# A change to a kernel

A Trainium2 kernel in raw Bass. Each change is traced through the code before it is run; then its result is given, and at the end why.

## The inputs

From the reference program:

~~~python
D_MODEL = 1024
BATCH = 1
SEQ = 2048
DEPTH = 1
MIX_WIDTH = D_MODEL
GROUP_WIDTH = MIX_WIDTH // 4
ATTN_HEADS = 4
ATTN_QK_DIM = GROUP_WIDTH // ATTN_HEADS // 2
ATTN_V_DIM = 2 * ATTN_QK_DIM
Q_BLOCK = 128
CONF_KERNEL = 31
SHORT_KERNEL = 3
POOL_WINDOWS = (2, 4, 8, 16)
POOL_GROUPS = len(POOL_WINDOWS)
POOL_GROUP_DIM = GROUP_WIDTH // POOL_GROUPS
D_FF = 4 * D_MODEL
EPS = 1e-6
N_MOD = 6
A_QK = ATTN_HEADS * 2 * ATTN_QK_DIM
A_V = ATTN_HEADS * ATTN_V_DIM
B_IN = 2 * GROUP_WIDTH
C_IN = 3 * GROUP_WIDTH
D_IN = GROUP_WIDTH
IN_WIDTH = 2 * A_QK + A_V + B_IN + C_IN + D_IN
IN_SPLITS = (A_QK, 2 * A_QK, 2 * A_QK + A_V, 2 * A_QK + A_V + B_IN, 2 * A_QK + A_V + B_IN + C_IN)
kernel_name = 'hybrid_parallel_headgroup_adaln_trunk'
_drawn_inputs = setup_inputs
def setup_inputs(seed: int = 0) -> dict:
    key = jax.random.key(seed)
    ks = jax.random.split(key, 24)
    f32 = jnp.float32
    nrm = lambda k, shape, sd: jax.random.normal(k, shape, f32) * sd
    L = DEPTH
    return {
        'x': nrm(ks[0], (BATCH, SEQ, D_MODEL), 1.0),
        'c': nrm(ks[1], (BATCH, D_MODEL), 1.0),
        'w_ada': nrm(ks[2], (L, D_MODEL, N_MOD * D_MODEL), D_MODEL ** -0.5),
        'b_ada': nrm(ks[3], (L, N_MOD * D_MODEL), 0.02),
        'norm1_g': 1.0 + nrm(ks[4], (L, D_MODEL), 0.02),
        'norm2_g': 1.0 + nrm(ks[5], (L, D_MODEL), 0.02),
        'w_in': nrm(ks[6], (L, D_MODEL, IN_WIDTH), D_MODEL ** -0.5),
        'w_out': nrm(ks[7], (L, MIX_WIDTH, D_MODEL), MIX_WIDTH ** -0.5),
        'q_norm_g': 1.0 + nrm(ks[8], (L, ATTN_QK_DIM), 0.02),
        'k_norm_g': 1.0 + nrm(ks[9], (L, ATTN_QK_DIM), 0.02),
        'lam_params': nrm(ks[10], (L, 4, ATTN_QK_DIM), 0.1),
        'attn_sub_g': 1.0 + nrm(ks[11], (L, ATTN_V_DIM), 0.02),
        'conf_dw_w': nrm(ks[12], (L, CONF_KERNEL, GROUP_WIDTH), CONF_KERNEL ** -0.5),
        'conf_dw_b': nrm(ks[13], (L, GROUP_WIDTH), 0.02),
        'conf_ln_g': 1.0 + nrm(ks[14], (L, GROUP_WIDTH), 0.02),
        'conf_ln_b': nrm(ks[15], (L, GROUP_WIDTH), 0.02),
        'short_conv_w': nrm(ks[16], (L, SHORT_KERNEL, GROUP_WIDTH), SHORT_KERNEL ** -0.5),
        'pool_w': nrm(ks[17], (L, POOL_GROUPS, POOL_GROUP_DIM, POOL_GROUP_DIM), POOL_GROUP_DIM ** -0.5),
        'pool_scale': 1.0 + nrm(ks[18], (L, GROUP_WIDTH), 0.1),
        'w_ff1': nrm(ks[19], (L, D_MODEL, D_FF), D_MODEL ** -0.5),
        'w_ff2': nrm(ks[20], (L, D_FF, D_MODEL), D_FF ** -0.5),
    }
def setup_inputs(seed=0):
    import zlib
    import numpy as np
    out = dict(_drawn_inputs(seed))
    spreads = {}
    factors = {'norm1_g': 3.268,
     'norm2_g': 14.17,
     'q_norm_g': 23.894,
     'k_norm_g': 22.683,
     'lam_params': 8.0,
     'attn_sub_g': 64.0,
     'conf_dw_b': 64.0,
     'conf_ln_g': 64.0,
     'conf_ln_b': 64.0,
     'pool_scale': 8.0}
    for name, (base, spread) in spreads.items():
        noise = np.random.default_rng([zlib.crc32(name.encode()), seed]).standard_normal(out[name].shape)
        drawn = base * np.exp(spread * noise) if base else spread * noise
        out[name] = __import__('jax').numpy.asarray(drawn.astype(out[name].dtype))
    for name, factor in factors.items():
        out[name] = (out[name] * factor).astype(out[name].dtype)
    return out
~~~

## The kernel

This version passes the check below. Parts that the changes do not touch are left out, as marked.

~~~python
from contextlib import ExitStack
import concourse.bass as bass
from concourse import mybir
F32 = mybir.dt.float32
F32R = mybir.dt.float32r
I32 = mybir.dt.int32
ROOT_BITS = 0x5F3759DF
ALU = mybir.AluOpType
ACT = mybir.ActivationFunctionType
AX = mybir.AxisListType
P = 128
SEQ = 2048
D = 1024
DC = D // P
NT = SEQ // P
HALF = SEQ // 2
HT = HALF // P
BLK = 512
NB = HALF // BLK
GW = 256
GC = GW // P
# ... lines 22 to 27 left out
TAPS = 31
STAPS = 3
POOL_HALO = 16
NEG = -1.0e30
SHARED = (6, 10)
def shared_taps(b):
# ... lines 34 to 40 stand in the diff
KC_OUT = 4
FG = D_FF // GW
PLAIN = 2
FAST = FG - PLAIN
BROADCASTS = 7
R_C, R_B, R_N1, R_N2 = 0, 8, 56, 64
R_DWB, R_LNG, R_LNB, R_PSC, R_END1 = 72, 74, 76, 78, 80
R_DWW, R_SW, R_END2 = 0, 62, 68
# ... lines 49 to 59 stand in the diff
                out += [(kind, h, c, b) for c in range(GC)]
    return out
LN_ROWS = {2: (0, 0, 0), 4: (0, 0, 1)}
LN_COLS = {("gate", 1): (0, 1, 0), ("val", 1): (0, 1, 1), ("bg", 0): (1, 0, 0), ("bg", 1): (1, 0, 1)}
# ... lines 64 to 94 left out
def running(counts):
    out = [0]
    for n in counts:
        out.append(out[-1] + n)
# ... lines 99 to 104 left out
AT_POS = {x: n for n, x in enumerate(AT_ITEMS)}
# ... lines 106 to 114 left out
def trunk(nc, x, c, w_ada, b_ada, norm1_g, norm2_g, w_in, w_out, q_norm_g, k_norm_g, lam_params,
# ... lines 116 to 118 left out
    with ctx:
# ... lines 120 to 125 left out
        qkv_d = nc.dram_tensor("qkv_scratch", (SEQ, 3 * GW), F32).ap()
# ... lines 127 to 159 left out
        conf = sb("conf", 154, [P, GC, TAPS - 1 + HALF])
# ... lines 161 to 165 left out
        ln_sq = [sb(f"ln_sq{h}", k, [P, GC, BLK]) for h, k in enumerate((170.5, 142))]
        ln_sig = [[sb(f"ln_sig{h}{cc}", k, [P, BLK]) for cc, k in enumerate(ks)]
                  for h, ks in enumerate(((174.5, 170.5), (146, 142)))]
        ln_rs = [sb(f"ln_rs{h}", k, [P, BLK]) for h, k in enumerate((176.5, 148))]
        stage = [sb(f"stage{s}", 179 + 2 * s, [P, BLK]) for s in range(2)]
        ud = sb("ud", 183, [P, GC, POOL_HALO + BLK])
# ... lines 172 to 185 left out
        att = sb("att", 150, [P, 8, GW])
        scores_x = [sb(f"scores_x{m}", 142 + 16 * m, [P, SEQ]) for m in range(2)]
        v_sb = sb("v_sb", 166, [P, NT, GW])
# ... lines 189 to 191 left out
        qk_in = [sb(f"qk_in{s}", 199 + 2 * s, [P, 2, GW]) for s in range(2)]
# ... lines 193 to 218 left out
        plain_hi = sb("plain_hi", 196, [P, DC, GW], F32R)
# ... lines 220 to 246 left out
        proj_ready = sem("proj_ready")
# ... lines 248 to 283 left out
        OUTS = projections()
        OUT_NO = {o: n for n, o in enumerate(OUTS)}
        def bank(o):
            return psum[:, (0, 2, 4, 5)[o % RING], :]
# ... lines 288 to 315 left out
        def ln_bank(h, b, s):
            if (h, b) == (1, 1):
                return at_bank(AT_POS["ln", 1, 1]) if s else psum[:, 2 * (SC_NO[LN_STEP] % 2), :]
            return bank(OUT_NO["ln", h, b, s])
        def ln_summed(h, b, s):
            if (h, b) == (1, 1):
                return (at_mm, AT_POS["ln", 1, 1] + 1) if s else (sc_mm, SC_NO[LN_STEP] + 1)
            return proj_ready, OUT_NO["ln", h, b, s] + 1
# ... lines 324 to 327 left out
        def released(o):
            kind, h, a, b = OUTS[o]
            if kind == "qk":
                return qn_ready, h * HT + a + 1
            if kind == "v":
                return v_ready, h * HT // 2 + a // 2 + 1
            if kind == "ln":
                return ln_read(h, a, b)
            n = chan_no(h, a, b)
            if kind in ("gate", "cg"):
                return gated_ready, n + h * NB * GC + (NB * GC if kind == "cg" else 0) + 1
            return {"ud": ud_ready, "pool": poolout_ready, "val": conf_ready, "xc": prod_ready,
                    "bg": short_ready}[kind], n + 1
# ... lines 341 to 345 left out
        x_v = x.rearrange("a (t p) d -> p (a t) d", p=P)
        out_v = out.rearrange("a (t p) d -> p (a t) d", p=P)
        qkv_v = qkv_d.rearrange("(t p) d -> p t d", p=P)
# ... lines 349 to 363 stand in the diff
            return v_turn(h, t) % 2
        def stores_before_qk(n):
            return qk_turn(n) // 2
# ... lines 367 to 380 left out
        def wo_no(hc, i):
            return 2 * NI + hc * KC_OUT + i
# ... lines 383 to 420 left out
        def _(sp):
# ... lines 422 to 437 left out
            def load_w_in(w):
                if w >= 3:
                    raw_free(w)
                c0 = ITEMS[w % NI][1]
                sp.dma_start(by_k8(w_raw_in(w)), w_in_v[:, :, c0:c0 + GW]).then_inc(w_in_loaded(w)[0], 16)
# ... lines 443 to 467 left out
            def store_qk(n):
                sp.wait_ge(qk_ready, n + 1)
                s = slot_of_qk(n)
                sp.dma_start(qkv_v[:, n, 0:2 * GW], qkv_out[s][:, :]).then_inc(qkv_st[s], 16)
            def store_v(h, t):
                s = slot_of_v(h, t)
                sp.wait_ge(v_ready, h * HT // 2 + t // 2 + 1)
                sp.dma_start(qkv_v[:, h * HT + t:h * HT + t + 2, 2 * GW:3 * GW],
                             qkv_out[s][:, :].rearrange("p (t d) -> p t d", t=2)).then_inc(qkv_st[s], 16)
# ... lines 477 to 487 left out
            def load_qk(i):
                if i >= 2:
# ... lines 490 to 499 stand in the diff
                    n = h * HT + t
                    if t == 0:
                        load_w_in(w0 + 2)
# ... lines 503 to 517 stand in the diff
                load_ada(h, 6)
# ... lines 519 to 524 stand in the diff
                if h:
                    store_ln(0, 1)
                if h == 0:
                    load_w_in(NI)
                store_mixer(h, 6, poolout_ready)
                if h == 0:
                    load_w_in(NI + 1)
# ... lines 532 to 545 left out
            sp.wait_ge(proj_ready, len(OUTS))
            sp.wait_ge(mod2_ready, 2)
            sp.wait_ge(h_ready, NT)
            def load_w_out(hc, i):
                if hc == 0 and i == 0:
                    raw_free(2 * NI)
# ... lines 552 to 561 left out
            sp.wait_ge(tap_added, SHARED_NO[2])
            sp.dma_start(v_sb[:, :, :], qkv_v[:, :, 2 * GW:3 * GW]).then_inc(v_ld, 16)
# ... lines 564 to 603 left out
            for hc in range(2):
                if hc:
                    for s in range(2):
                        sp.wait_ge(attt_st[s], 32)
                    for i, done in enumerate((2, 3, 5)):
# ... lines 609 to 621 left out
                for t in range(HT):
                    n = hc * HT + t
                    if n == 2:
                        sp.wait_ge(wlo_ready, 2 * NI + KC_OUT)
# ... lines 626 to 629 left out
                    if t == 2:
                        sp.dma_start(by_k8(w_raw[:, :]), w_ff1_v[:, :, 0:GW]).then_inc(w1p_ld, 16)
                def load_w1(g):
                    for kb, done in enumerate((5, 7)):
# ... lines 634 to 637 left out
                        sp.dma_start(w1_full[:, 4 * kb:4 * kb + 4, :],
                                     w_ff1_v[:, 4 * kb:4 * kb + 4, bass.ds(g * GW, GW)]).then_inc(w1_ld[kb], 16)
# ... lines 640 to 643 left out
                for g in range(1, PLAIN):
                    sp.wait_ge(mix_ready, HT * (hc + 1))
                    sp.dma_start(w1_full[:, :, :], w_ff1_v[:, :, g * GW:(g + 1) * GW]).then_inc(w1p_ld, 16)
# ... lines 647 to 659 left out
        def _(pool):
# ... lines 661 to 672 left out
            pool.memset(ones_mean[:, :], 1.0 / GW)
# ... lines 674 to 683 left out
            def windows(n, cc):
# ... lines 685 to 688 left out
                u = ud[:, cc, :]
                link(pool.tensor_tensor(out=win_a[:, 1:end], in0=u[:, 1:end], in1=u[:, 0:end - 1], op=ALU.add))
                last = pool.tensor_tensor(out=win_b[:, 3:end], in0=win_a[:, 3:end], in1=win_a[:, 1:end - 2], op=ALU.add)
                if cc:
                    link(last)
                    link(pool.tensor_tensor(out=win_a[:, 7:end], in0=win_b[:, 7:end], in1=win_b[:, 3:end - 4], op=ALU.add))
                    last = pool.tensor_tensor(out=win_b[:, 15:end], in0=win_a[:, 15:end], in1=win_a[:, 7:end - 8], op=ALU.add)
                last.then_inc(win_ready, 1)
# ... lines 697 to 704 left out
            def add_taps(b, first, last):
                for n in range(first, last):
                    j, cc = shared_taps(b)[GC + n]
                    n += SHARED_NO[b]
                    pool.wait_ge(tap_ready, n + 1)
                    pool.wait_ge(tap_first, GC * (b + 1))
                    if n >= GC:
                        pool.wait_ge(tap_added, n - GC + 1)
                    y = acc[:, cc, b * BLK:(b + 1) * BLK]
                    pool.tensor_tensor(out=y, in0=y, in1=tap[n % 4][:, :], op=ALU.add).then_inc(tap_added, 1)
            def modulation(h, k):
                if k:
# ... lines 717 to 719 left out
                    for n, acc_k in enumerate(mod_sums(h)):
                        last = pool.tensor_tensor(out=acc_k, in0=acc_k, in1=ada[:, n * D:(n + 1) * D], op=ALU.add)
                    last.then_inc(ada_used, 1)
                    pool.wait_ge(ada_used, h * DC + k + 1)
            for h in range(2):
# ... lines 725 to 727 left out
                        modulation(h, t // 2)
                modulation(h, 4)
                if h:
# ... lines 731 to 736 stand in the diff
                    if b == 0:
# ... lines 738 to 744 stand in the diff
            def split_tail(n, a):
                pool.wait_ge(split_hi, 2 * n + a + 1)
                hi, lo = heads_tails(a)
# ... lines 748 to 793 left out
        def _(act):
            A = nc.scalar.activation
            def w_in_head(w):
# ... lines 797 to 799 left out
                A(w_hi[w % 3][:, :], w_raw_in(w), ACT.Copy).then_inc(whi_ready, 1)
# ... lines 801 to 804 left out
            def modulate(n, tmp, gain, shift):
# ... lines 806 to 808 left out
                for k in range(DC):
                    last = A(tmp[:, k, :], ps_t[n // NT][:, k, :], ACT.Identity, scale=gain[:, k:k + 1], bias=shift[:, k:k + 1])
                last.then_inc(hmod_ready, 1)
            def h_head(n, tmp):
                act.wait_ge(hmod_ready, n + 1)
                t = n % HT
                A(h_hi[:, :, t * P:(t + 1) * P], tmp[:, :, :], ACT.Copy).then_inc(hhi_ready, 1)
# ... lines 816 to 820 left out
            A(ident_r[:, :], ident[:, :], ACT.Copy)
            A(mask_r[:, :], h_tmp[:, 0, :], ACT.Copy).then_inc(act_chain, 1)
            act.wait_ge(tab_t, 1)
            A(col1[:, :], psum[:, 0, 0:R_END1], ACT.Copy).then_inc(tab_col, 1)
            A(col2[:, :], psum[:, 1, 0:R_END2], ACT.Copy).then_inc(tab_col, 1)
# ... lines 826 to 837 left out
            def qk_square(n):
                o = OUT_NO["qk", n // HT, n % HT, 0]
                act.wait_ge(proj_ready, o + 1)
                if n:
                    act.wait_ge(qss_ready, n)
                A(qk_sq[:, :], bank(o), ACT.Square).then_inc(qsq_ready, 1)
# ... lines 844 to 848 left out
            def begin_sum(b):
                act.wait_ge(conf_ready, NB * GC + GC * (b + 1))
                act.wait_ge(ln_st[b], 16)
                for j, cc in shared_taps(b)[:GC]:
                    A(acc[:, cc, b * BLK:(b + 1) * BLK], conf[:, cc, b * BLK + j:b * BLK + j + BLK], ACT.Copy,
                      scale=col2[:, R_DWW + GC * j + cc:R_DWW + GC * j + cc + 1]).then_inc(tap_first, 1)
            def make_taps(b, first, last):
                for n in range(first, last):
                    j, cc = shared_taps(b)[GC + n]
                    n += SHARED_NO[b]
                    if n >= 4:
                        act.wait_ge(tap_added, n - 3)
                    A(tap[n % 4][:, :], conf[:, cc, b * BLK + j:b * BLK + j + BLK], ACT.Copy,
                      scale=col2[:, R_DWW + GC * j + cc:R_DWW + GC * j + cc + 1]).then_inc(tap_ready, 1)
            def move_conv(h, b):
                act.wait_ge(conv_ready, NB * h + b + 1)
                for cc in range(GC):
                    last = A(acc[:, cc, b * BLK:(b + 1) * BLK], conv_bank(cc), ACT.Copy)
                last.then_inc(conv_moved, 1)
# ... lines 868 to 888 left out
            def each_block(kind, h, evacuate, middle=lambda: None):
                for b in range(NB):
                    if b:
                        middle()
                    for cc in range(GC):
                        o = OUT_NO[kind, h, cc, b]
                        act.wait_ge(proj_ready, o + 1)
                        evacuate(o, cc, b, chan_no(h, cc, b))
            def to_ud(o, cc, b, n):
                if n >= GC:
                    act.wait_ge(halo_saved, n - GC + 1)
                A(ud[:, cc, POOL_HALO:], bank(o), ACT.Copy).then_inc(ud_ready, 1)
            def to_gated(func):
                def evacuate(o, cc, b, n):
                    A(gated[:, cc, b * BLK:(b + 1) * BLK], bank(o), func).then_inc(gated_ready, 1)
                return evacuate
            def to_pool_stage(o, cc, b, n):
                if n >= 2:
                    act.wait_ge(stage_st[n % 2], 16 * stores_of_stage(n, False))
                A(stage[n % 2][:, :], bank(o), ACT.Copy, scale=col1[:, R_PSC + cc:R_PSC + cc + 1]).then_inc(poolout_ready, 1)
                if n >= NB * GC:
                    last = SHARED_NO[2] - SHARED_NO[1] + n - 2 * NB * GC
                    make_taps(1, last, last + 1)
            def scale_ada(h, k):
# ... lines 913 to 917 left out
                for n, acc_k in enumerate(mod_sums(h)):
                    w = ada[:, n * D:(n + 1) * D]
                    ins = A(w if k else acc_k, w, ACT.Copy, scale=silu_c[:, k:k + 1])
# ... lines 921 to 924 left out
            def copy_v(h, t):
                o, s = OUT_NO["v", h, t, 0], slot_of_v(h, t)
                act.wait_ge(proj_ready, o + 1)
                if stores_before_v(h, t):
                    act.wait_ge(qkv_st[s], 16 * stores_before_v(h, t))
                A(qkv_out[s][:, :], bank(o), ACT.Copy).then_inc(v_ready, 1)
            for h in range(2):
                w0 = h * NI
                for t in range(HT):
# ... lines 934 to 938 left out
                    if n + 2 + h < NT:
                        rms_root(n + 2 + h)
                    if t:
# ... lines 942 to 949 stand in the diff
                        w_in_head(w0 + 3)
                    if t % 2:
                        scale_ada(h, t // 2)
                    if h and t == 2:
                        ln_square(0, 0)
                    if h and t == 4:
# ... lines 956 to 962 stand in the diff
                    act.wait_ge(prod_ready, NB * GC * h)
                    ln_silu(0, 0)
                each_block("gate", h, to_gated(ACT.Sigmoid), lambda: w_in_head(w0 + 4))
                w_in_head(w0 + 5)
# ... lines 967 to 969 left out
                    ln_root(0, 1)
                scale_ada(h, 6)
# ... lines 972 to 978 stand in the diff
                    if h:
                        ln_silu(0, 1)
                each_block("ud", h, to_ud, middle)
                w_in_head(w0 + 8)
                act.wait_ge(conf_ready, NB * GC * (h + 1))
                each_block("cg", h, to_gated(ACT.Copy))
                if h == 0:
# ... lines 986 to 992 stand in the diff
                if h == 0:
                    w_in_head(NI + 1)
                    for n in (HT, HT + 1):
                        modulate(n, h_tmp, gain1, shift1)
                        if n == HT:
                            act.wait_ge(proj_ready, OUT_NO["bg", 0, GC - 1, 0] + 1)
# ... lines 999 to 1001 left out
            def split_head(n, a):
# ... lines 1003 to 1008 left out
                A(hi, src, ACT.Copy).then_inc(split_hi, 1)
            def read_turn(x):
                kind, i, f = x
                n = AT_POS[x]
                if kind == "ln":
# ... lines 1014 to 1017 left out
                if kind == "stack":
# ... lines 1019 to 1021 left out
                elif kind == "att":
# ... lines 1023 to 1030 left out
                A(dst, src, ACT.Copy).then_inc(at_read, 1)
# ... lines 1032 to 1043 left out
            def wo_head(hc, i, before=None):
# ... lines 1045 to 1048 left out
                A(by_k4(hi) if hc == 0 and i > 1 else hi, wo_raw(hc, i), ACT.Copy).then_inc(whi_ready, 1)
            def mix_head(n):
                act.wait_ge(mix_ld[n % 2], 16 * (n // 2 + 1))
                t = n % HT
                A(h_hi[:, :, t * P:(t + 1) * P], mix_in[n % 2][:, :, :], ACT.Copy).then_inc(mixhi_ready, 1)
# ... lines 1054 to 1059 left out
            act.wait_ge(proj_ready, len(OUTS))
            for x in at_items(-1):
                read_turn(x)
            for u in range(STEPS):
# ... lines 1064 to 1073 left out
                for n, x in enumerate(items[:early]):
# ... lines 1075 to 1081 left out
                for n, x in enumerate(items[early:]):
# ... lines 1083 to 1090 left out
            for hc in range(2):
                n0 = hc * HT
                for t in range(HT):
# ... lines 1094 to 1096 left out
                    if hc == 0 and t == 1:
                        for f in range(GC):
                            act.wait_ge(last_mm, f + 1)
                            A(att_t_last[:, f, :], psum[:, 2 + f, :], ACT.Copy).then_inc(last_read, 1)
                    if t == HT - 1:
                        act.wait_ge(w1p_ld, 16 * (PLAIN * hc + 1))
                        act.wait_ge(wo_part, 2 * hc + 1)
                        A(w_hi[2][:, :], w_raw[:, :], ACT.Copy).then_inc(w1p_hi, 1)
# ... lines 1105 to 1112 left out
                def w2_head(g):
                    act.wait_ge(w2_folded, g + (FG * hc + 1))
                    A(w_hi[3][:, :], w_full[3][:, :], ACT.Copy).then_inc(w2_hi, 1)
                def u_head(g, n, j, b):
                    act.wait_ge(sq_ready, 4 * g + (4 * FG * hc + n))
                    A(u_hi[j][b][:, :], u_full[j][b][:, :], ACT.Copy).then_inc(uhi_ready, 1)
                def plain_head(g):
                    act.wait_ge(w1p_ld, 16 * (PLAIN * hc + g + 1))
                    A(plain_hi[:, :, :], w1_full[:, :, :], ACT.Copy).then_inc(w1p_hi, 1)
                def comb_head(i, step):
                    act.wait_ge(t_summed, 4 * hc + step)
                    hi, low, full = combined(i)
                    A(hi, full, ACT.Copy).then_inc(t_hi, 1)
# ... lines 1126 to 1135 left out
                def w1_head(g, i, ready):
                    act.wait_ge(*ready)
                    hi, low, full = weights(i)
                    A(hi, full, ACT.Copy).then_inc(w1_hi_ready, 1)
# ... lines 1140 to 1148 left out
                def plain(g):
                    def relu(f):
# ... lines 1151 to 1153 left out
                        bank = ((2, 3) if g == 0 else (1, 3))[f % 2]
                        A(u_full[f % 2][f // 2][:, :], psum[:, bank, :], ACT.Relu).then_inc(relu_ready, 1)
# ... lines 1156 to 1177 left out
                def fast(g):
                    n = fast_no(g)
                    act.wait_ge(fast_mm, 7 * n + 1)
                    A(psum[:, 1, :], psum[:, 0, :], ACT.Copy).then_inc(seeded, 1)
                    w1_head(g, 5, (w1_sum[3], n + 1))
                    act.wait_ge(fast_mm, 7 * n + 2)
                    A(u_part[:, :], psum[:, 2, :], ACT.Copy).then_inc(copied, 1)
                    w1_head(g, 6, (w1_sum[0], n + 1))
                    act.wait_ge(fast_mm, 7 * n + 3)
                    A(psum[:, 3, :], psum[:, 1, :], ACT.Copy).then_inc(reseeded, 1)
# ... lines 1188 to 1211 left out
        def _(dve):
# ... lines 1213 to 1251 left out
            def w_in_tail(w):
                dve.wait_ge(whi_ready, w + 1)
                V.tensor_tensor(out=w_lo[w % 3][:, :], in0=w_raw_in(w), in1=f32(w_hi[w % 3][:, :]),
                                op=ALU.subtract).then_inc(wlo_ready, 1)
# ... lines 1256 to 1326 left out
            def conv_taps(h):
                for b in range(NB):
                    marks = []
                    dve.wait_ge(conf_ready, NB * GC * h + GC * (b + 1))
                    taps = TAPS - (SHARED[b] if h else 0)
                    for j in range(taps):
                        for cc in range(GC):
# ... lines 1334 to 1342 left out
                            if h == 0 and j == taps - 1 and cc == GC - 1:
                                ins.then_inc(conv_ready, 1)
                            else:
                                marks.append(mark(ins))
                            yield
                    if h:
                        dve.wait_ge(tap_added, SHARED_NO[b + 1])
# ... lines 1350 to 1357 left out
                link(V.tensor_copy(conf[:, :, 0:TAPS - 1], conf[:, :, HALF:HALF + TAPS - 1]))
            def pump(taps, n):
                for _ in range(n):
                    next(taps, None)
# ... lines 1362 to 1383 left out
            def pooled(h, cc, b):
# ... lines 1385 to 1388 left out
                for part, win in ((slice(0, 64), win_a), (slice(64, P), win_b)):
                    if first:
                        link(V.tensor_tensor(out=win[part, POOL_HALO:2 * POOL_HALO], in0=win[part, POOL_HALO:2 * POOL_HALO],
                                             in1=inv_first[part, cc, :], op=ALU.mult))
                        V.tensor_tensor(out=y[part, 0:first], in0=win[part, POOL_HALO:2 * POOL_HALO],
                                        in1=ud[part, cc, POOL_HALO:2 * POOL_HALO], op=ALU.subtract)
                    last = V.scalar_tensor_tensor(out=y[part, first:BLK], in0=win[part, POOL_HALO + first:],
                                                  scalar=inv_win[part, cc:cc + 1], in1=ud[part, cc, POOL_HALO + first:],
                                                  op0=ALU.mult, op1=ALU.subtract)
                last.then_inc(pool_y, 1)
                dve.wait_ge(pool_y, n + 1)
                V.tensor_copy(ud[:, cc, 0:POOL_HALO], ud[:, cc, BLK:BLK + POOL_HALO]).then_inc(halo_saved, 1)
            def in_prod(h, cc, b):
                o = OUT_NO["xc", h, cc, b]
                dve.wait_ge(proj_ready, o + 1)
                dve.wait_ge(gated_ready, (2 * h + 1) * NB * GC + GC * b + cc + 1)
                V.tensor_tensor(out=prod[:, cc, STAPS - 1 + b * BLK:STAPS - 1 + (b + 1) * BLK], in0=bank(o),
                                in1=gated[:, cc, b * BLK:(b + 1) * BLK], op=ALU.mult).then_inc(prod_ready, 1)
            def short(h, cc, b):
# ... lines 1408 to 1417 left out
                o = OUT_NO["bg", h, cc, b]
                dve.wait_ge(proj_ready, o + 1)
                V.tensor_tensor(out=y, in0=y, in1=bank(o), op=ALU.mult).then_inc(short_ready, 1)
            def read_norm_vector(h):
                dve.wait_ge(mod2_mm, 2 * h + 1)
                r = R_B + (3 + h) * DC
                vector = V.scalar_tensor_tensor(out=(gain2 if h else shift2)[:, :], in0=psum[:, 6, 0:DC], scalar=float(GW),
# ... lines 1425 to 1430 left out
            def read_gate(h):
                dve.wait_ge(mod2_mm, 2 * h + 2)
                dve.wait_ge(bias_ld, 16 * (h + 1))
                V.scalar_tensor_tensor(out=gate_row[:, h, :], in0=psum[:, 6:8, :].rearrange("p a n -> p (a n)"),
                                       scalar=float(GW), in1=ada[:, 0:D], op0=ALU.mult, op1=ALU.add).then_inc(mod2_ready, 1)
# ... lines 1436 to 1440 left out
            taps = iter(())
            blocks = [(cc, b) for b in range(NB) for cc in range(GC)]
            for h in range(2):
                w0 = h * NI
                for t in range(HT):
# ... lines 1446 to 1456 left out
                    if t == 0:
                        w_in_tail(w0 + 2)
                    if h and t == 2:
                        ln_sub(0, 0)
# ... lines 1461 to 1467 stand in the diff
                pump(taps, 9 * TAPS)
                if h:
                    ln_sub(0, 1)
                w_in_tail(w0 + 4)
                w_in_tail(w0 + 5)
                for cc, b in blocks:
                    blk = slice(b * BLK, (b + 1) * BLK)
                    o = OUT_NO["val", h, cc, b]
                    dve.wait_ge(proj_ready, o + 1)
                    dve.wait_ge(gated_ready, 2 * h * NB * GC + GC * b + cc + 1)
                    V.tensor_tensor(out=conf[:, cc, TAPS - 1 + b * BLK:TAPS - 1 + (b + 1) * BLK], in0=bank(o),
                                    in1=gated[:, cc, blk], op=ALU.mult).then_inc(conf_ready, 1)
                    if (cc, b) == (GC - 1, 0):
# ... lines 1481 to 1489 stand in the diff
                    dve.wait_ge(qkv_st[q], 16 * (h + 1) * (HT + HT // 2) // 2)
                for cc, b in blocks:
                    pump(taps, {(0, 0): 4, (1, 0): 8, (0, 1): 3, (1, 1): 3}[cc, b])
                    pooled(h, cc, b)
                    if (cc, b) == (0, 0):
                        w_in_tail(w0 + 7)
                    if (cc, b) == (0, 1):
                        w_in_tail(w0 + 8)
                pump(taps, 20)
                if h:
                    dve.wait_ge(lnout_ready, NB * GC)
                link(V.tensor_copy(prod[:, :, 0:STAPS - 1], halo2[:, :, :]))
                read_norm_vector(h)
                for cc, b in blocks:
                    in_prod(h, cc, b)
                    if h == 0 and cc == b == 0:
                        w_in_tail(NI)
                    if (cc, b) != blocks[-1]:
                        pump(taps, 4 if (cc, b) == (0, 0) and h == 0 else 6)
                read_gate(h)
                dve.wait_ge(prod_ready, NB * GC * (h + 1))
                if h:
                    ln_sub(1, 0)
                for cc, b in blocks:
                    short(h, cc, b)
                    if h == 0 and cc == b == 0:
                        w_in_tail(NI + 1)
                    if h == 0 and (cc, b) == (GC - 1, 0):
                        load_squares(HT + 2)
                        h_tail(HT, h_tmp)
                        scale_rows(HT + 2)
                    if h or b == 0:
                        pump(taps, 3)
                    if h and (cc, b) == (GC - 1, 0):
                        ln_scale(1, 0)
                    if h == 0 and (cc, b) == (0, 1):
                        h_tail(HT + 1, h_tmp)
                if h == 0:
                    link(V.tensor_copy(halo2[:, :, :], prod[:, :, HALF:HALF + STAPS - 1]))
            dve.wait_ge(proj_ready, len(OUTS))
            def read_scores(u, between):
                s = u % 8
                before = slot_before(u)
                if before is not None:
# ... lines 1534 to 1538 left out
                for k, (m, c0, n) in enumerate(items):
# ... lines 1540 to 1565 left out
            def read_o(i):
# ... lines 1567 to 1570 left out
                V.tensor_tensor(out=att[:, i % 8, :].rearrange("p (a d) -> p a d", d=VD),
                                in0=psum[:, 6 + i % 2, 0:GW].rearrange("p (a d) -> p a d", d=VD), op=ALU.mult,
# ... lines 1573 to 1595 left out
            for u in range(STEPS):
# ... lines 1597 to 1600 left out
                if u < UNITS:
                    read_scores(u, older)
                else:
                    older()
                if u >= 8 and u % HEADS == 0 and u // HEADS - 2 < NT:
                    read_o(u // HEADS - 2)
                pump(taps, 4 if u < 3 else 9 * TAPS)
                if 0 <= u - LN_STEP - 3 < 4:
                    inverted = ln_inverse(u - LN_STEP - 3)
                if 0 <= u - LN_STEP - 7 < GC:
                    ln_scale_part(u - LN_STEP - 7, inverted)
                j = att_stage(u, 1)
                if j is not None:
# ... lines 1614 to 1630 left out
            for hc in range(2):
# ... lines 1632 to 1710 left out
                def difference_tail():
                    hi, low, _ = combined(2)
                    dve.wait_ge(t_hi, 4 * hc + 1)
                    for a, full in enumerate(difference()):
# ... lines 1715 to 1810 left out
                def fast(g, last=False):
# ... lines 1812 to 1837 left out
                    if last:
# ... lines 1839 to 1858 left out
                fast(FG - 1, last=True)
# ... lines 1860 to 1868 left out
        def _(pe):
            M = nc.tensor.matmul
            def mm3(dst, terms):
                last = len(terms) - 1
                for n, (ah, al, bh, bl) in enumerate(terms):
                    M(dst, ah, bh, start=(n == 0), stop=False)
                    M(dst, ah, bl, start=False, stop=False)
                    ins = M(dst, al, bh, start=False, stop=(n == last))
# ... lines 1877 to 1904 left out
            def item_ready(w):
                pe.wait_ge(wlo_ready, w + 1)
            def w8(w, part):
                return by_k8(part[w % 3][:, :])
            def project_rows(h, t, w, dst):
                tok = slice(t * P, (t + 1) * P)
                wh, wl = w8(w, w_hi), w8(w, w_lo)
                return mm3(dst, [(h_hi[:, k, tok], h_lo[:, k, tok], wh[:, k, :], wl[:, k, :]) for k in range(DC)])
            def project_cols(kind, h, w, before={}):
                item_ready(w)
                wh, wl = w8(w, w_hi), w8(w, w_lo)
                for b in range(NB):
                    if h and (kind, b) in LN_COLS:
                        layer_norm(*LN_COLS[kind, b])
                    for cc in range(GC):
                        if (cc, b) in before:
                            before[cc, b]()
                        o = OUT_NO[kind, h, cc, b]
                        free(o)
                        col, tok = slice(cc * P, (cc + 1) * P), slice(b * BLK, (b + 1) * BLK)
                        ins = mm3(bank(o), [(wh[:, k, col], wl[:, k, col], h_hi[:, k, tok], h_lo[:, k, tok])
                                            for k in range(DC)])
                        ins.then_inc(proj_ready, 1)
# ... lines 1928 to 1948 left out
            def layer_norm(h, b, s):
                free(OUT_NO["ln", h, b, s])
                ln_sum(h, b, s).then_inc(proj_ready, 1)
            def project_v(h, t):
# ... lines 1953 to 1959 stand in the diff
            for h in range(2):
                w0 = h * NI
                for t in range(HT):
# ... lines 1963 to 1967 left out
                    o = OUT_NO["qk", h, t, 0]
                    pe.wait_ge(h_ready, n + 1)
                    free(o)
                    item_ready(w0)
# ... lines 1972 to 1987 stand in the diff
                for b in range(NB):
                    for cc in range(GC):
                        o = OUT_NO["pool", h, cc, b]
# ... lines 1991 to 1994 left out
                        M(bank(o), pool_blk[:, cc, :], pool_in[:, cc, b * BLK:(b + 1) * BLK],
                          start=True, stop=True).then_inc(proj_ready, 1)
                project_cols("bg", h, w0 + 8, {} if h else {
# ... lines 1998 to 2002 left out
            def turn(x):
                kind, i, f = x
# ... lines 2005 to 2007 left out
                if kind == "ln":
                    ln_sum(1, 1, 1).then_inc(at_mm, 1)
                    return
                if kind == "stack":
# ... lines 2012 to 2015 left out
                elif kind == "att":
# ... lines 2017 to 2025 left out
                for m, src in enumerate(srcs):
                    ins = nc.tensor.transpose(at_bank(n)[:, m * P:(m + 1) * P], src, ident[:, :])
                ins.then_inc(at_mm, 1)
            def product(x):
                kind, u, g = x
                if kind != "at":
# ... lines 2032 to 2070 left out
            for u in range(STEPS):
# ... lines 2072 to 2074 left out
                for k in range(max(pairs, len(items))):
                    if k < pairs:
                        score(u, k)
                    if k < len(items):
                        turn(items[k])
                        behind.append(items[k])
# ... lines 2081 to 2085 left out
            def out_part(hc, n, t, cb, i, first, last):
                o, col, tok = 2 * n + cb, slice(cb * BLK, (cb + 1) * BLK), slice(t * P, (t + 1) * P)
                slot = wo_slot(hc, i)
                for kk in range(2):
# ... lines 2090 to 2093 left out
                    ins = M(psum[:, 4 + o % 4, :], h_lo[:, k, tok], wh, start=False, stop=last and kk == 1,
# ... lines 2095 to 2097 left out
            for hc in range(2):
                n0 = hc * HT
                for t in range(HT):
                    n = n0 + t
                    pe.wait_ge(mix_ready, n + 1)
                    if t == 0:
                        for i in range(KC_OUT):
                            item_ready(wo_no(hc, i))
# ... lines 2106 to 2113 left out
                        continue
# ... lines 2115 to 2223 left out
def kernel(**inputs):
# ... lines 2225 to 2229 left out
    for name in INPUTS:
        a = np.ascontiguousarray(inputs[name])
        arrays["in_" + name] = a
        args.append(nc.dram_tensor("in_" + name, a.shape, mybir.dt.from_np(a.dtype), kind="ExternalInput").ap())
# ... lines 2234 to 2237 left out
~~~

## The check

Each version is built for the chip and then run in the instruction-level simulator with its race detector on. The run must end, and the outputs must be finite and agree with the reference within bounds. A version can fail by a data race, a semaphore race, a deadlock, NaN or inf, wrong values, a read of memory that it has not written, or a refusal by the build. The simulator fills memory that was never written with NaN and refuses most reads of bytes that still belong to an earlier tile. The race detector takes semaphore waits and drains, with what follows from them, as order. Queue order serves between TensorE's matmuls and transposes, except in the row-tile case below; on another engine it does not order a compute instruction's write after an earlier compute instruction's read, whatever the distance. It also counts as data races, when nothing orders them, two engines on one PSUM bank and 32-partition quadrant, reads included; two matmuls from different row tiles of one tiling mode into one bank and quadrant; and two Pool instructions in which different Q7 cores both read or both write the same 16 partitions, the cores being counted from each operand's start partition. A wait on an engine's compute instruction covers its earlier compute instructions. Most reads of SBUF or PSUM bytes last written under another tensor's name are refused, padding included.

## Change 1, to the kernel above

~~~diff
--- before.py
+++ after.py
@@ -34,7 +34,7 @@
     return [(j, cc) for j in range(TAPS - SHARED[b], TAPS) for cc in range(GC)]
 SHARED_NO = [0, len(shared_taps(0)) - GC, len(shared_taps(0)) + len(shared_taps(1)) - 2 * GC]
 Q0, K0, V0, VAL0, GATE0, BG0, CG0, XC0, UD0 = range(0, 9 * GW, GW)
-ITEMS = [("q", Q0), ("k", K0), ("v", V0), ("gate", GATE0), ("val", VAL0), ("ud", UD0),
+ITEMS = [("q", Q0), ("k", K0), ("gate", GATE0), ("val", VAL0), ("v", V0), ("ud", UD0),
          ("cg", CG0), ("xc", XC0), ("bg", BG0)]
 NI = len(ITEMS)
 ITEM = DC * GW
@@ -49,11 +49,14 @@
 def projections():
     out = []
     for h in range(2):
-        for t in range(0, HT, 2):
+        for t in range(HT):
             if h and t in LN_ROWS:
                 out.append(("ln",) + LN_ROWS[t])
-            out += [("qk", h, t, 0), ("qk", h, t + 1, 0), ("v", h, t, 0)]
-        for kind in ("gate", "val", "ud", "cg", "xc", "pool", "bg"):
+            out.append(("qk", h, t, 0))
+        for kind in ("gate", "val", "v", "ud", "cg", "xc", "pool", "bg"):
+            if kind == "v":
+                out += [("v", h, t, 0) for t in range(0, HT, 2)]
+                continue
             for b in range(NB):
                 if h and (kind, b) in LN_COLS:
                     out.append(("ln",) + LN_COLS[kind, b])
@@ -349,15 +352,17 @@
         mix_v = mix_d.rearrange("(k p) t -> p k t", p=P)
         def used(w):
             h, i = divmod(w, NI)
-            if i < 3:
-                last = ("v", h, HT - 2, 0) if i == 2 else ("qk", h, HT - 1, 0)
+            if i < 2:
+                last = ("qk", h, HT - 1, 0)
+            elif ITEMS[i][0] == "v":
+                last = ("v", h, HT - 2, 0)
             else:
                 last = (ITEMS[i][0], h, GC - 1, NB - 1)
             return proj_ready, OUT_NO[last] + 1
         def qk_turn(n):
-            return n // 2 * 3 + n % 2
+            return n + n // HT * HT // 2
         def v_turn(h, t):
-            return (h * HT + t) // 2 * 3 + 2
+            return (h + 1) * HT + h * HT // 2 + t // 2
         def slot_of_qk(n):
             return qk_turn(n) % 2
         def slot_of_v(h, t):
@@ -490,10 +495,6 @@
                     sp.wait_ge(split_lo, 2 * (i - 1))
                 sp.dma_start(qk_in[i % 2][:, :, :],
                              qkv_v[:, i, 0:2 * GW].rearrange("p (a d) -> p a d", a=2)).then_inc(qk_ld[i % 2], 16)
-            def store_turn(n):
-                store_qk(n)
-                if n % 2:
-                    store_v(n // HT, n % HT - 1)
             for h in range(2):
                 w0 = h * NI
                 for t in range(HT):
@@ -503,15 +504,15 @@
                     if n + 2 + 2 * h < NT:
                         load_x(n + 2 + 2 * h)
                     if t >= 2:
-                        store_turn(n - 2)
+                        store_qk(n - 2)
                     if t == 2:
                         load_w_in(w0 + 3)
                     if t % 2 == 0:
                         load_ada(h, t // 2)
-                store_turn(h * HT + HT - 2)
+                store_qk(h * HT + HT - 2)
                 load_ada(h, 4)
                 load_w_in(w0 + 4)
-                store_turn(h * HT + HT - 1)
+                store_qk(h * HT + HT - 1)
                 load_w_in(w0 + 5)
                 load_ada(h, 5)
                 load_w_in(w0 + 6)
@@ -519,6 +520,8 @@
                 if h:
                     store_ln(0, 0)
                 load_w_in(w0 + 7)
+                for t in range(0, HT, 2):
+                    store_v(h, t)
                 load_ada(h, 7)
                 load_bias(h)
                 load_w_in(w0 + 8)
@@ -731,6 +734,8 @@
                     ln_out(0, 0)
                 modulation(h, 5)
                 modulation(h, 6)
+                if h:
+                    add_taps(0, 0, SHARED_NO[1])
                 for b in range(NB):
                     for cc in range(GC):
                         windows(chan_no(h, cc, b), cc)
@@ -738,7 +743,6 @@
                         modulation(h, 7)
                     if h and b == 0:
                         ln_out(0, 1)
-            add_taps(0, 0, SHARED_NO[1])
             add_taps(1, 0, 3)
             pool.wait_ge(norm_read, 2)
             add_taps(1, 3, SHARED_NO[2] - SHARED_NO[1])
@@ -942,8 +946,6 @@
                         qk_root(n - 1)
                     if t + 1 + h < HT:
                         h_head(n + 1 + h, h_tmp)
-                    if t >= 2 and t % 2 == 0:
-                        copy_v(h, t - 2)
                     if t == 0:
                         w_in_head(w0 + 2)
                     if t == HT - 1:
@@ -956,7 +958,6 @@
                         ln_root(0, 0)
                 qk_square(h * HT + HT - 1)
                 qk_root(h * HT + HT - 1)
-                copy_v(h, HT - 2)
                 scale_ada(h, 4)
                 if h:
                     move_conv(0, 1)
@@ -972,7 +973,15 @@
                 w_in_head(w0 + 6)
                 if h:
                     begin_sum(0)
+                copy_v(h, 0)
+                if h:
                     make_taps(0, 0, 4)
+                for t in range(2, HT, 2):
+                    copy_v(h, t)
+                    if h and t < HT - 2:
+                        make_taps(0, 2 + t, 4 + t)
+                if h:
+                    make_taps(0, HT, SHARED_NO[1])
                 def middle():
                     w_in_head(w0 + 7)
                     scale_ada(h, 7)
@@ -986,7 +995,6 @@
                     w_in_head(NI)
                     move_conv(0, 0)
                 else:
-                    make_taps(0, 4, SHARED_NO[1])
                     begin_sum(1)
                     make_taps(1, 0, SHARED_NO[2] - SHARED_NO[1] - 4)
                 each_block("pool", h, to_pool_stage)
@@ -1461,7 +1469,7 @@
                     if h and t == 5:
                         ln_scale(0, 0)
                     else:
-                        pump(taps, 5)
+                        pump(taps, 2)
                 w_in_tail(w0 + 3)
                 qk_sums(h * HT + HT - 1)
                 qk_normalise(h * HT + HT - 1)
@@ -1481,9 +1489,8 @@
                         taps = conv_taps(h)
                     if (cc, b) in ((GC - 1, 0), (0, 1)):
                         pump(taps, 6)
-                    if (cc, b) == (0, 1):
-                        w_in_tail(w0 + 6)
-                pump(taps, 3)
+                w_in_tail(w0 + 6)
+                pump(taps, 30)
                 if h:
                     ln_scale(0, 1)
                 for q in range(2):
@@ -1953,7 +1960,7 @@
                 o = OUT_NO["v", h, t // 2 * 2, 0]
                 if t % 2 == 0:
                     free(o)
-                return project_rows(h, t, h * NI + 2, bank(o)[:, t % 2 * GW:(t % 2 + 1) * GW])
+                return project_rows(h, t, h * NI + 4, bank(o)[:, t % 2 * GW:(t % 2 + 1) * GW])
             def next_tile(n):
                 pe.wait_ge(mod2_ready, 1)
                 transposes(n, x_in[n % 2])
@@ -1972,16 +1979,15 @@
                     project_rows(h, t, w0, bank(o)[:, 0:GW])
                     item_ready(w0 + 1)
                     project_rows(h, t, w0 + 1, bank(o)[:, GW:2 * GW]).then_inc(proj_ready, 1)
-                    if t == 1:
-                        item_ready(w0 + 2)
-                    if t in (1, HT - 1):
-                        project_v(h, t - 1)
-                    if t and t != HT - 2:
-                        ins = project_v(h, t)
-                        if t % 2:
-                            ins.then_inc(proj_ready, 1)
-                for i, kind in enumerate(("gate", "val", "ud", "cg")):
-                    project_cols(kind, h, w0 + 3 + i)
+                project_cols("gate", h, w0 + 2)
+                project_cols("val", h, w0 + 3)
+                item_ready(w0 + 4)
+                for t in range(HT):
+                    ins = project_v(h, t)
+                    if t % 2:
+                        ins.then_inc(proj_ready, 1)
+                project_cols("ud", h, w0 + 5)
+                project_cols("cg", h, w0 + 6)
                 modulation(h, 0)
                 project_cols("xc", h, w0 + 7)
                 modulation(h, 1)
~~~

### Trace

1. The diff, in order.
- `ITEMS`: the v weights move from index 2 to index 4; gate becomes 2 and val 3. This touches `w_hi`/`w_lo` slots w % 3.
- `projections()`: the v outputs move behind val, so the PSUM ring order changes.
- `used`, `qk_turn`, `v_turn`: follow the new order (`qkv_out` slots, `qkv_st`).
- SP: `store_turn` is removed; `store_v` comes after `load_w_in(w0 + 7)`.
- Pool: `add_taps(0, ...)` moves ahead of the windows of h = 1.
- ACT: `copy_v` comes after `w_in_head(w0 + 6)`, mixed with `make_taps(0, ...)`.
- DVE: pumps change, 5 to 2 per token tile and 3 to 30 after val; `w_in_tail(w0 + 6)` moves behind the val loop.
- PE: v is projected after val, from item w0 + 4.

2. Weight slots. Does any head overwrite weights still in use? w0 + 6 takes slot 0, where w0 + 3 (val) stood. `used(w0 + 3)` is then val's last output, and ACT requests it before `copy_v`. DVE makes that tail only after its val loop, which is consistent. w0 + 7 replaces w0 + 4 (v): `used` gives ("v", h, HT - 2, 0), and `middle()` runs after all the `copy_v` calls. w0 + 8 replaces ud, requested after the ud block. No cycle here.

3. `qkv_out` slots. qk turns are 0..7 for h = 0 and 8 + 4 = 12..19 for h = 1 (`n // HT * HT // 2` is 4). v turns are 8..11 and 20..23. All 24 are distinct and match the store order on SP. Per slot that is 6 stores per half, which equals DVE's `16 * (h + 1) * (HT + HT // 2) // 2` = 96 and 192. The numbering holds.

4. SP and ACT around v. `store_v` waits for `v_ready`; SP then loads ada 7. ACT needs ada 7 only in `middle()`, after every `copy_v`. `copy_v(0, 0)` needs qk stores 0, 2, 4, 6 of slot 0, issued earlier on SP. `load_w_in(w0 + 7)` comes before the stores; its raw buffer depends on item w0 + 6, whose tail DVE makes behind the val loop (the body of `raw_free` is left out). No cycle shows.

5. Shared taps of block 0. `SHARED = (6, 10)` gives 12 and 20 pairs; `SHARED_NO = [0, 12 - 2, 32 - 4]` = [0, 10, 28]. ACT makes 0..3, then 4..5 at t = 2, 6..7 at t = 4, and 8..9 after t = 6. All ten are made, each n >= 4 waiting for `tap_added` n - 3. Pool adds them before any window, after modulations 5 and 6, whose `scale_ada` calls come earlier on ACT. `begin_sum(0)` waits for `ln_st[0]`, and `store_ln(0, 0)` stands before the v stores on SP. `tap_added` reaches 10 with nothing needed from DVE beyond the val loop and the `w_in_tail(w0 + 6)` behind it.

6. DVE's generator in h = 1. Block 0 yields (31 - 6) * 2 = 50 times, then `dve.wait_ge(tap_added, SHARED_NO[b + 1])` asks for 10. Block 1 yields (31 - 10) * 2 = 42 times, then asks for 28. The wait for 28 is executed by `next` call 93, plus any yields in the left-out lines 1350 to 1357; call that number y.

7. Counting calls in h = 1. `taps = conv_taps(h)` is created at (1, 0) of val.
- val: 6 + 6 = 12.
- `pump(taps, 30)`: 42.
- the pooled loop, 4 + 8 + 3 + 3: 46, 54, 57, 60.
- `pump(taps, 20)`: 80.
- `in_prod`, 6 after each block but the last: 86, 92, 98.

Call 51 falls in the pump of 8 before `pooled(1, 1, 0)`. It needs `tap_added` 10, which step 5 supplies. With y = 0, call 93 falls in the pump after the third `in_prod`, (cc, b) = (0, 1).

The old total there was 71. With the four pumps of 3 in the `short` loop it became 83, and the wait for 28 fell in the scores loop (87, 91, 95), after all `in_prod` calls.

8. Can `tap_added` reach 28 while DVE stands there? Number 27 is item 17 of block 1. ACT makes items 0..13 with `make_taps(1, 0, SHARED_NO[2] - SHARED_NO[1] - 4)`. Items 14..17 are made one by one inside `to_pool_stage`, with `last = SHARED_NO[2] - SHARED_NO[1] + n - 2 * NB * GC` = 18 + n - 8. Item 17 therefore needs n = 7, the last pool output, and `each_block` waits for its `proj_ready` first.

9. Can PE produce that output? `projections()` puts four xc outputs and then four pool outputs, and no layer norm between them, since `LN_COLS` names only gate, val and bg. `bank(o)` takes `(0, 2, 4, 5)[o % RING]`, so with a ring of four the last pool output reuses the bank of xc (1, 1).

`released` for xc returns `prod_ready`, n + 1, and n = 7 gives 8. DVE has done 4 in h = 0 and three in h = 1, so `prod_ready` is 7. Its eighth increment is `in_prod(1, 1, 1)`, which stands behind the pump in DVE's program. The `free` body and lines 1991 to 1994 are left out. But overwriting a bank that `in_prod` has not yet read would need this very release, so an ordered kernel has the wait.

10. The cycle: DVE waits for `tap_added` 28; Pool waits for `tap_ready` 28; ACT waits for `proj_ready` of the last pool output; PE waits for `prod_ready` 8; DVE would raise that only after its wait. Could y move the wait out of this pump? The calls there are 93 to 98, so any y from 0 to 5 leaves it inside. One yield per block, or one per cc, is y = 1 or 2, counting only block 0's yields. A larger y would be needed to escape.

11. h = 0. There is no `tap_added` wait, and a block yields 62. The calls are 42, 60, then 80 in the pump of 20, so block 1 starts before `in_prod`. If the left-out lines wait there for `conv_moved`, `move_conv(0, 0)` stands on ACT after cg and `w_in_head(NI)`, which needs cg projected. cg needs ud released (the `released` line for ud names `ud_ready`), and the `pooled` calls are already issued. That closes. In h = 1 the smaller pumps of 2 are made up by `pump(taps, 9 * TAPS)` before `move_conv(0, 1)` is needed.

12. Weighing. The slots, store counts and block 0 taps agree with one another. The enlarged pump of 30 carries DVE to block 1's wait for 28 one `in_prod` too early, and the last shared tap depends on that `in_prod`. The cycle runs through semaphore waits on in-order queues, so it occurs on every schedule. The forecast is a deadlock in h = 1; the remaining doubt is the number of yields in the left-out lines.

Verdict before the run: it deadlocks (chance of passing: 7 in 100).

### Result

The version deadlocked.

~~~text
DeadlockException: Deadlock detected!
simulate(): machine quiescent with 5 timeline(s) still parked — deadlock:
  Core 0: ACT waits for PE, PE waits for DVE, DVE waits for PL, PL waits for ACT.
  The program has branches, so an instruction said to be still to come may never run.
  Core 0: ACT is stuck at I-1951 (EventSemaphore, just before kernel.py:912): proj_ready (Sem146) is 79 and must be >= 80. PE I-9712 (Matmult, kernel.py:2001) would add 1, but comes 1 instruction after I-9711, where PE is stuck; 6 more instructions would add to it.
  Core 0: PE is stuck at I-9711 (EventSemaphore, just before kernel.py:2001): prod_ready (Sem158) is 7 and must be >= 8. DVE I-4599 (TensorTensor, kernel.py:1413) would add 1, but comes 4 instructions after I-4593, where DVE is stuck.
  Core 0: DVE is stuck at I-4593 (EventSemaphore, just before kernel.py:1361): tap_added (Sem219) is 27 and must be >= 28. PL I-1007 (TensorTensor, kernel.py:717) would add 1, but comes 1 instruction after I-1006, where PL is stuck.
  Core 0: PL is stuck at I-1006 (EventSemaphore, just before kernel.py:717): tap_ready (Sem218) is 27 and must be >= 28. ACT I-1954 (Activation, kernel.py:865) would add 1, but comes 2 instructions after I-1951, where ACT is stuck.
  Core 0: SP is stuck at I-428 (DMACopy, kernel.py:488): poolout_ready (Sem171) is 7 and must be >= 8. ACT I-1952 (Activation, kernel.py:912) would add 1, but comes 1 instruction after I-1951, where ACT is stuck.
~~~

## Trying a fix

Step 10 found this cycle: DVE lacks tap_added 28, PL tap_ready 28, ACT proj_ready 80, PE prod_ready 8. Step 7 names pump(taps, 30). Its extra 27 calls serve h = 0, whose generator feeds the reduced token pumps; h = 1 needs the old 3.

~~~diff
--- before.py
+++ after.py
@@ -1491,5 +1491,5 @@
                         pump(taps, 6)
                 w_in_tail(w0 + 6)
-                pump(taps, 30)
+                pump(taps, 3 if h else 30)
                 if h:
                     ln_scale(0, 1)
~~~

In h = 1 the calls end at 71 after the third in_prod and at 83 after short, so the wait for 28 falls in the scores loop, as before the change. Block 0's wait, call 51, falls in pump(taps, 20), where ten shared taps need nothing more from DVE. The h = 0 half is unchanged and already ran. The risk is a later race or deadlock over the moved v stores that the first fault hid. Chance of passing: 80 in 100.

The patched version passed the check.

The run confirms the cycle and its cure in the simulator; the patched version was not run on a chip. All four `in_prod` now precede the wait for 28. The patch gives up the longer pump in h = 1 and keeps the rest of the change. By the count, with y = 0, up to 24 there would still leave call 93 behind the third `in_prod` pump; no run tested that. That the extra calls serve h = 0 is an inference.

## Why change 1 failed

The rule that decides the case: a generator's wait stands in its engine's queue at the place of whichever call reaches it, so no work that the awaited count depends on may stand behind that call on the same queue. It comes from the code and the message. Before the change the low call total at the last `in_prod` pump protected these lines. By the Trainium skill's TensorE page, VectorE and ScalarE queues are strict FIFO, GPSIMD's is strict FIFO per Q7 core, and TensorE's matmuls stay in program order. So the four-engine cycle would hang a chip too; this was not run on one.

The trace in hindsight. Steps 6 to 10 decided it and hold: the count of 93 calls, the last shared tap tied to the last pool output, and the `prod_ready` release of that bank. Two points rested on left-out lines: the body of `free` with the lines around the pool matmuls (step 9), and the extra yields y (steps 6 and 10). The result settles the first, since PE is parked on `prod_ready`, and confines y to 0 to 5. Step 11's h = 0 path rested partly on unseen lines; the failing run went past it into h = 1, and the patched version passed with that half unchanged. No second fault was named, and none showed.

To carry over. When a change moves how many calls drive a generator that holds a semaphore wait, count the calls up to that wait and check that no work still behind it on the same queue is needed to raise the semaphore.
